# A change to a kernel

A Trainium2 kernel in raw Bass. Each change is traced through the code before it is run; then its result is given, and at the end why.

## The inputs

From the reference program:

~~~python
D_MODEL = 2048
BATCH = 1
SEQ = 256
DEPTH = 1
ATTN_WIDTH = D_MODEL // 2
CONV_WIDTH = D_MODEL - ATTN_WIDTH
D_MIX = ATTN_WIDTH + CONV_WIDTH
DIFF_HEAD_DIM = 64
N_DIFF_HEADS = ATTN_WIDTH // (2 * DIFF_HEAD_DIM)
CONV_KERNEL = 31
Q_BLOCK = 128
PEER_HEADS = 8
PEER_KEYS = 128
N_EXPERTS = PEER_KEYS * PEER_KEYS
PEER_TOPK = 16
PEER_KEY_DIM = 256
PEER_TOK_BLOCK = 64
EPS = 1e-6
IN_COLS = 3 * ATTN_WIDTH + 2 * CONV_WIDTH
kernel_name = "hybrid_diffattn_conformer_peer_block"
_drawn_inputs = setup_inputs
def setup_inputs(seed: int = 0) -> dict:
    key = jax.random.key(seed)
    ks = jax.random.split(key, 24)
    D = D_MODEL
    f32 = jnp.float32
    nrm = lambda k, shape, s: jax.random.normal(k, shape, f32) * s
    gain = lambda k, shape: 1.0 + nrm(k, shape, 0.05)
    return {
        "x": nrm(ks[0], (BATCH, SEQ, D), 1.0),
        "c": nrm(ks[1], (BATCH, D), 1.0),
        "w_ada": nrm(ks[2], (DEPTH, D, 6 * D), 0.2 * D ** -0.5),
        "b_ada": nrm(ks[3], (DEPTH, 6 * D), 0.01),
        "g_pre_mix": gain(ks[4], (DEPTH, D)),
        "g_post_mix": gain(ks[5], (DEPTH, D)),
        "g_pre_ffn": gain(ks[6], (DEPTH, D)),
        "g_post_ffn": gain(ks[7], (DEPTH, D)),
        "w_in": nrm(ks[8], (DEPTH, D, IN_COLS), D ** -0.5),
        "lambda_q1": nrm(ks[9], (DEPTH, DIFF_HEAD_DIM), 0.1),
        "lambda_k1": nrm(ks[10], (DEPTH, DIFF_HEAD_DIM), 0.1),
        "lambda_q2": nrm(ks[11], (DEPTH, DIFF_HEAD_DIM), 0.1),
        "lambda_k2": nrm(ks[12], (DEPTH, DIFF_HEAD_DIM), 0.1),
        "g_subln": gain(ks[13], (DEPTH, 2 * DIFF_HEAD_DIM)),
        "conv_w": nrm(ks[14], (DEPTH, CONV_KERNEL, CONV_WIDTH), CONV_KERNEL ** -0.5),
        "conv_b": nrm(ks[15], (DEPTH, CONV_WIDTH), 0.01),
        "conv_ln_g": gain(ks[16], (DEPTH, CONV_WIDTH)),
        "conv_ln_b": nrm(ks[17], (DEPTH, CONV_WIDTH), 0.01),
        "w_out": nrm(ks[18], (DEPTH, D_MIX, D), D_MIX ** -0.5),
        "peer_wq": nrm(ks[19], (DEPTH, D, PEER_HEADS * PEER_KEY_DIM), D ** -0.5),
        "peer_k1": nrm(ks[20], (DEPTH, PEER_KEYS, PEER_KEY_DIM // 2), (PEER_KEY_DIM // 2) ** -0.5),
        "peer_k2": nrm(ks[21], (DEPTH, PEER_KEYS, PEER_KEY_DIM // 2), (PEER_KEY_DIM // 2) ** -0.5),
        "peer_u": nrm(ks[22], (DEPTH, N_EXPERTS, D), D ** -0.5),
        "peer_v": nrm(ks[23], (DEPTH, N_EXPERTS, D), (PEER_HEADS * PEER_TOPK) ** -0.5),
    }
def setup_inputs(seed=0):
    import zlib
    import numpy as np
    out = dict(_drawn_inputs(seed))
    spreads = {}
    factors = {'g_pre_mix': 3.672,
     'g_post_mix': 4.355,
     'g_post_ffn': 8.0,
     'lambda_q1': 8.0,
     'lambda_k1': 8.0,
     'lambda_k2': 31.777,
     'g_subln': 5.113,
     'conv_b': 8.0,
     'conv_ln_g': 5.733,
     'conv_ln_b': 8.0,
     'lambda_q2': 2.778}
    for name, (base, spread) in spreads.items():
        noise = np.random.default_rng([zlib.crc32(name.encode()), seed]).standard_normal(out[name].shape)
        drawn = base * np.exp(spread * noise) if base else spread * noise
        out[name] = __import__('jax').numpy.asarray(drawn.astype(out[name].dtype))
    for name, factor in factors.items():
        out[name] = (out[name] * factor).astype(out[name].dtype)
    return out
~~~

## The kernel

This version passes the check below. Parts that the changes do not touch are left out, as marked.

~~~python
from contextlib import ExitStack
import math
import concourse.bass as bass
from concourse import mybir
P = 128
D = 2048
T = 256
KC = D // P
HEADS = 8
HEAD_DIM = 64
TAPS = 31
PAD = TAPS - 1
CONV_CHUNKS = 8
PEER_HEADS = 8
KEYS = 128
TOPK = 16
EPS = 1e-6
LAMBDA_INIT = 0.8 - 0.6 * math.exp(-0.3 * 0)
SCALE = 1.0 / math.sqrt(HEAD_DIM)
SLOPES = [2.0 ** (-8.0 * (h + 1.0) / HEADS) for h in range(HEADS)]
FAR = 1e30
LOWEST = -3e38
RAW = 4
WIDE = 8
UNIT = 1024
UCH = UNIT // P
BLOCKS = D // P
PAIRS = HEADS // 2
QK_BLOCKS = 4
SLOTS = 8
EXPERT_BLOCKS = KEYS
def at(i, step, first):
    return first if i is None else i * step + first
STEPS = {"w": 1, "p": 2, "a": 1, "g": 1}
class Phase:
    def __init__(self, before, n, pattern, group=None, row=0, ring=RAW):
        assert len(pattern) % ring == 0
        self.ring, self.before = ring, before
        self.landings = before.landings_end if before else [0] * WIDE
        self.landings_end = [k + (n * len(pattern) // ring if place < ring else 0)
                             for place, k in enumerate(self.landings)]
        self.n, self.pattern, self.group, self.row = n, pattern, group, row
        self.u = before.u_end if before else 0
        self.first = {k: before.end[k] if before else 0 for k in STEPS}
        self.per = len(pattern)
        self.each = {k: pattern.count(k) for k in STEPS}
        self.u_end = self.u + n * self.per
# ... lines 48 to 50 left out
    def nth(self, j):
        same = "ag" if self.pattern[j] in "ag" else "wp"
        return sum(k in same for k in self.pattern[:j])
    def landed(self, j, i):
        return at(i, 16 * (self.per // self.ring), 16 * (self.landings[j % self.ring] + j // self.ring + 1))
    def user_before(self, j):
        if j >= self.ring:
            return self, 0, j - self.ring
        ph = self.before
        while ph and j >= ph.ring:
            ph = ph.before
        return ph and (ph, ph.n - 1, ph.per - ph.ring + j)
    def halves(self, n):
        places = [j for j, k in enumerate(self.pattern) if k in "wp"]
        return places[2 * n:2 * n + 2]
    def done(self, j, i):
        kind = self.pattern[j]
        n = STEPS[kind]
        return at(i, n * self.each[kind], n * (self.first[kind] + self.pattern[:j].count(kind) + 1))
PH_WQ = Phase(None, BLOCKS // 4, "wwwwwwww")
PH_UP = Phase(PH_WQ, EXPERT_BLOCKS // 16, "wpwpa" * 4, 5)
PH_ROUTE = Phase(PH_UP, EXPERT_BLOCKS // 16, "w" * 16)
PH_DOWN = Phase(PH_ROUTE, EXPERT_BLOCKS // 8, "w" * 16)
LOADS = "aaw" * KC + "wawwawawwa" * PAIRS + "aaw" * KC
N_A, N_W = LOADS.count("a"), LOADS.count("w")
A_AT = [n for n, kind in enumerate(LOADS) if kind == "a"]
W_AT = [n for n, kind in enumerate(LOADS) if kind == "w"]
W_QKV, W_OUT = KC, KC + 6 * PAIRS
A_GATE, A_FFN = 2 * KC, 3 * KC
MIX_FIRST, MIX_SECOND = (0, 1, 4, 5), (2, 3, 6, 7)
B_UP = PH_UP.block
B_END = B_UP + EXPERT_BLOCKS
GROUPS = EXPERT_BLOCKS // 4
# ... lines 84 to 86 left out
ALU = mybir.AluOpType
ACT = mybir.ActivationFunctionType
AXX = mybir.AxisListType.X
def build_block(nc, x, c, c_row, w_ada, w_gate_f, b_cols, g_cols, rows, w_front, lambdas, g_subln, conv_w,
                conv_vecs, peer_wq, peer_keys, peer_u, peer_v, out):
    with ExitStack() as ctx:
        def sb(name, shape, dt=F32):
            return ctx.enter_context(nc.sbuf_tensor(name, shape, dt))
        def sem(name):
            return ctx.enter_context(nc.semaphore(name))
# ... lines 97 to 99 left out
        def region(start, *shape):
            n = int(math.prod(shape))
            v = big[:, start:start + n]
            if len(shape) == 2:
                v = v.rearrange("p (a b) -> p a b", b=shape[1])
            if len(shape) == 3:
                v = v.rearrange("p (a b c) -> p a b c", b=shape[1], c=shape[2])
            return v
# ... lines 108 to 125 left out
        o_n = region(24432, 2, T)
        conv_wt = region(24944, CONV_CHUNKS, TAPS)
        conv_v = region(25192, 3, CONV_CHUNKS)
        lam_in = region(25216, 4, HEAD_DIM)
        stat = region(25472, 2, T)
        acc_gate = region(25984, D)
        gate_row = region(28032, D)
        g_row = region(30080, D)
        keysT = region(32128, 2, KEYS)
        diag = region(32512, 2, P)
        ff_tok = region(18432, 2, D)
# ... lines 137 to 156 left out
        with nc.sbuf_tensor("early", [P, 6 * D], F32) as early:
# ... lines 158 to 161 left out
        w_hi = sb("w_hi", [P, 2, UNIT], F32R)
# ... lines 163 to 183 left out
        oh1 = oh[:, 0:2 * T].rearrange("p (a t k) -> p a t k", a=2, k=P)
        oh2 = oh[:, 2 * T:4 * T].rearrange("p (a t k) -> p a t k", a=2, k=P)
        gel_in = (oh[:, :].rearrange("p (a t) -> p a t", t=T), stage[:, :, :])
        tiny = sb("tiny", [P, 32])
        lam_sum, lam_exp, neg_lam = tiny[:, 0:2], tiny[:, 2:4], tiny[:, 4:5]
        mx = [tiny[:, 8:12], tiny[:, 12:16]]
        sums = [tiny[:, 16:20], tiny[:, 20:24]]
        rcp = [tiny[:, 24:28], tiny[:, 28:32]]
        ps = ctx.enter_context(nc.psum_tensor("ps", [P, 8, 512], F32))
        x_saved = nc.dram_tensor("x_saved", (P, 2 * D), F32, kind="Internal").ap()
        gate_saved = nc.dram_tensor("gate_saved", (1, D), F32, kind="Internal").ap()
        gel_saved = nc.dram_tensor("gel_saved", (GROUPS, P, 4 * T), F32, kind="Internal").ap()
        landed = [sem(f"landed{j}") for j in range(RAW)]
        slot_in = [sem(f"slot_in{j}") for j in range(SLOTS)]
        mod_used, w_used = sem("mod_used"), sem("w_used")
        c_in, x_in, small_in, bias_in, last_bias_in = (sem("c_in"), sem("x_in"), sem("small_in"), sem("bias_in"),
                                                       sem("last_bias_in"))
        hi_ready, lo_ready, split_used, ada_used = (sem("hi_ready"), sem("lo_ready"), sem("split_used"),
                                                    sem("ada_used"))
        lo_pool = sem("lo_pool")
        unit_done = {"w": lo_ready, "p": lo_pool, "a": ada_used}
        gemm_evac = sem("gemm_evac")
        consts, pool = sem("consts"), sem("pool")
        vec, s_first = sem("vec"), sem("s_first")
        silu_c = sem("silu_c")
        x_sq, x_var, x_root, x_diag, xn_ready = (sem("x_sq"), sem("x_var"), sem("x_root"), sem("x_diag"),
                                                 sem("xn_ready"))
        xn_put = sem("xn_put")
        mod_made, h_made_first = sem("mod_made"), sem("h_made_first")
        glu_done, sig_ready, glu_ready, tap = sem("glu_done"), sem("sig_ready"), sem("glu_ready"), sem("tap")
        qk_evac, v_evac = sem("qk_evac"), sem("v_evac")
        s_ready, s_read, neg_max, exp_done = sem("s_ready"), sem("s_read"), sem("neg_max"), sem("exp_done")
        a_ready, aT_ready, aT_copied = sem("a_ready"), sem("aT_ready"), sem("aT_copied")
        o_ready, o_ss, o_var, o_root, o_rcp = sem("o_ready"), sem("o_ss"), sem("o_var"), sem("o_root"), sem("o_rcp")
        on_ready, oT_ready, y_ready = sem("on_ready"), sem("oT_ready"), sem("y_ready")
# ... lines 219 to 225 left out
                                                     sem("x2_root"), sem("x2_diag"))
        turned, mod_f, h_hi, h_ready = sem("turned"), sem("mod_f"), sem("h_hi"), sem("h_ready")
        h_put = sem("h_put")
        x2_saved, x2_back = sem("x2_saved"), sem("x2_back")
        gate_f_sum, gate_f_made, gate_f_saved, gate_f_back = (sem("gate_f_sum"), sem("gate_f_made"),
                                                              sem("gate_f_saved"), sem("gate_f_back"))
        sc_ready, sc_copied = sem("sc_ready"), sem("sc_copied")
        gate_in, gate_exp, sel_ready, selT_ready, selT_copied = (sem("gate_in"), sem("gate_exp"),
                                                                 sem("sel_ready"), sem("selT_ready"),
                                                                 sem("selT_copied"))
        oh_ready, oh_used, w_evac = sem("oh_ready"), sem("oh_used"), sem("w_evac")
        gel_out = (sem("gel_out0"), sem("gel_out1"))
        gel_back = (sem("gel_back0"), sem("gel_back1"))
        at_made = sem("at_made")
        at_hi, at_lo = sem("at_hi"), sem("at_lo")
        f_sq, f_gated, f_var, f_root, out_ready, out_done = (sem("f_sq"), sem("f_gated"), sem("f_var"),
                                                             sem("f_root"), sem("out_ready"), sem("out_done"))
        N_SMALL = 9
        block = ctx.enter_context(nc.Block())
        def consumed(n):
            kind = LOADS[n]
            return (mod_used if kind == "a" else w_used), LOADS[:n + 1].count(kind)
        def arrived(n):
            return slot_in[n % SLOTS], 16 * (n // SLOTS + 1)
        def low_part(engine, ph, j, i):
            s = ph.s + ph.nth(j)
            engine.wait_ge(hi_ready, at(i, ph.s_per, s + 1))
            steps = STEPS[ph.pattern[j]]
            for n in range(steps):
                part = slice(n * UNIT // steps, (n + 1) * UNIT // steps)
                engine.tensor_tensor(w_lo[:, s % 2, part], ring[j % ph.ring][:, part],
                                     w_hi[:, s % 2, part].bitcast(F32), ALU.subtract)\
                    .then_inc(unit_done[ph.pattern[j]], 1)
        @block.sync
        def _(sp):
# ... lines 261 to 273 left out
            def bring(ph, i, w, block0=0, after=None):
                for j, kind in enumerate(ph.pattern):
# ... lines 276 to 285 left out
                    if after:
                        after(j, i)
            sp.dma_start(c_all, c_row.partition_broadcast(P)).then_inc(c_in, 16)
            for tt in range(2):
                sp.dma_start(x_tok[:, tt, :], x[tt]).then_inc(x_in, 16)
            for n, kind in enumerate(LOADS):
                if n >= SLOTS:
                    sp.wait_ge(*consumed(n - SLOTS))
                nth = LOADS[:n].count(kind)
                src = w_ada[nth] if kind == "a" else w_front[nth]
                sp.dma_start(slots[n % SLOTS], src).then_inc(slot_in[n % SLOTS], 16)
            for n in range(2):
                sp.wait_ge(*consumed(len(LOADS) - SLOTS + n))
            def gel_group(g, i):
                src = gel_saved[g] if i is None else gel_saved[bass.ds(i * 2 + g, 1)].rearrange("o p n -> (o p) n")
                sp.dma_start(gel_in[g % 2].rearrange("p a t -> p (a t)"), src).then_inc(gel_back[g % 2], 16)
# ... lines 302 to 314 left out
            def gel_next(j, i):
                if j in (3, 11):
                    g = 1 + j // 8
                    sp.wait_ge(at_made, at(i, 2, g - 1))
                    gel_group(g, i)
            def gel_last(j, i):
                if j == 3:
                    sp.wait_ge(at_made, GROUPS - 2)
                    gel_group(GROUPS - 1, None)
# ... lines 324 to 340 left out
        def _(gp):
# ... lines 342 to 359 left out
            gp.wait_ge(pool, 4)
            gp.dma_start(acc_gate[0:1, :], rows[0:1, :]).then_inc(bias_in, 16)
            gp.wait_ge(y_ready, PAIRS)
            gp.memset(acc_last, 0.0).then_inc(pool, 1)
            gp.wait_ge(pool, 5)
            gp.dma_start(acc_last[0:1, :], rows[1:2, :]).then_inc(last_bias_in, 16)
            with gp.Fori(0, PH_UP.n) as i:
                for j, kind in enumerate(PH_UP.pattern):
                    if kind == "p":
                        low_part(gp, PH_UP, j, i)
        @block.scalar
        def _(act):
            act.dma_start(cT[:, :], c).then_inc(c_in, 16)
            act.dma_start(b_col[:, :, :], b_cols).then_inc(small_in, 16)
            act.dma_start(g_col[:, :, :], g_cols).then_inc(small_in, 16)
            act.dma_start(lam_in, lambdas.partition_broadcast(P)).then_inc(small_in, 16)
            act.dma_start(gsub[:, :], g_subln).then_inc(small_in, 16)
            act.dma_start(conv_wt, conv_w).then_inc(small_in, 16)
            act.dma_start(conv_v, conv_vecs).then_inc(small_in, 16)
            act.dma_start(keysT[:, 0, :], peer_keys[0]).then_inc(small_in, 16)
            act.dma_start(keysT[:, 1, :], peer_keys[1]).then_inc(small_in, 16)
            act.dma_start(g_row, rows[2, :].partition_broadcast(P)).then_inc(small_in, 16)
            act.wait_ge(c_in, 32)
            act.activation(c_all, c_all, ACT.Silu).then_inc(silu_c, 1)
            act.activation(cT[:, :], cT[:, :], ACT.Silu).then_inc(silu_c, 1)
            act.wait_ge(lam_dots, 2)
            act.activation(lam_exp, lam_sum, ACT.Exp).then_inc(lam_e, 1)
            act.wait_ge(x_in, 32)
            for tt in range(2):
                act.activation(mg[:, tt, :], x_tok[:, tt, :], ACT.Square, accum_out=x_st[:, tt:tt + 1])\
                    .then_inc(x_sq, 1)
            act.wait_ge(x_var, 1)
            act.activation(x_st[:, :], x_st[:, :], ACT.Sqrt).then_inc(x_root, 1)
            for b in range(8):
                act.wait_ge(xn_ready, b + 1)
                act.activation(hT[:, 2 * b:2 * b + 2, :].rearrange("p a b -> p (a b)"), ps[:, b, :], ACT.Copy)\
                    .then_inc(xn_put, 1)
            for k in range(KC):
                act.wait_ge(xn_put, k // 2 + 1)
                act.wait_ge(mod_made, k + 1)
                act.activation(hT[:, k, :], hT[:, k, :], ACT.Identity, bias=modc[:, 0, k:k + 1],
                               scale=modc[:, 1, k:k + 1]).then_inc(h_made_first, 1)
            for ch in range(CONV_CHUNKS):
                if ch < 6:
                    act.wait_ge(glu_done, ch // 2 + 1)
                else:
                    act.wait_ge(w_used, KC)
                act.activation(sig[:, ch, :], ps[:, 4 + ch // 2, (ch % 2) * T:(ch % 2 + 1) * T], ACT.Sigmoid)\
                    .then_inc(sig_ready, 1)
            def put_qk(p, j):
                e = QK_BLOCKS * p + j
                act.wait_ge(w_used, W_QKV + 6 * p + j + 1)
                if p >= 2:
                    act.wait_ge(s_ready, 2 * p - 2)
                act.activation(qk[:, QK_BLOCKS * (p % 2) + j, :], ps[:, e % 2, 0:T], ACT.Copy).then_inc(qk_evac, 1)
            def put_v(p):
                act.wait_ge(w_used, W_QKV + 6 * p + 6)
                if p >= 2:
                    act.wait_ge(o_ready, 2 * p - 2)
                act.activation(v_tok[:, p % 2, :, :].rearrange("p a b -> p (a b)"), ps[:, 4, :], ACT.Copy)\
                    .then_inc(v_evac, 1)
            def exps(h):
                act.wait_ge(neg_max, h + 1)
                for m in range(2):
                    for qb, (a, b) in enumerate(((0, 128), (128, 384))):
                        done = act.activation(probs[:, h % 2, m, a:b], probs[:, h % 2, m, a:b], ACT.Exp,
                                              bias=mx[h % 2][:, 2 * m + qb:2 * m + qb + 1], scale=SCALE,
                                              accum_out=sums[h % 2][:, 2 * m + qb:2 * m + qb + 1])
                done.then_inc(exp_done, 1)
            def put_aT(h):
                act.wait_ge(aT_ready, h + 1)
                if h >= 2:
                    act.wait_ge(o_ready, h - 1)
                act.activation(aT[:, h % 2, :], ps[:, 6, 0:384], ACT.Copy).then_inc(aT_copied, 1)
            def head_squares(h):
                act.wait_ge(o_ready, h + 1)
                if h >= 2:
                    act.wait_ge(oT_ready, h // 2)
                for qb in range(2):
                    col = 2 * (h % 2) + qb
                    done = act.activation(o_n[:, h % 2, qb * P:(qb + 1) * P], ps[:, 7, col * P:(col + 1) * P], ACT.Square,
                                          accum_out=o_st[:, col:col + 1])
                done.then_inc(o_ss, 1)
            def head_norm(p):
                act.wait_ge(o_var, p + 1)
                act.activation(o_st[:, :], o_st[:, :], ACT.Sqrt).then_inc(o_root, 1)
                act.wait_ge(o_rcp, p + 1)
                for col in range(4):
                    done = act.activation(o_n[:, col // 2, (col % 2) * P:(col % 2 + 1) * P],
                                          ps[:, 7, col * P:(col + 1) * P], ACT.Copy, scale=o_st[:, col:col + 1])
                done.then_inc(on_ready, 1)
            def put_y(p):
                act.wait_ge(oT_ready, p + 1)
                act.activation(yT[:, 2 * p:2 * p + 2, :].rearrange("p a b -> p (a b)"), ps[:, 6, :], ACT.Copy,
                               scale=gsub[:, 0:1]).then_inc(y_ready, 1)
# ... lines 455 to 471 left out
                put_v(p)
            exps(HEADS - 1)
            put_aT(HEADS - 2)
            act.wait_ge(ln_cent, 1)
            act.activation(conv_sq, convT, ACT.Square).then_inc(ln_sq, 1)
            head_squares(HEADS - 2)
            put_aT(HEADS - 1)
            act.wait_ge(ln_var, 1)
            act.activation(stat[:, 1, :], stat[:, 1, :], ACT.Sqrt).then_inc(ln_root, 1)
            for ch in range(CONV_CHUNKS):
                act.wait_ge(ln_n, 1 + ch // 4)
                act.activation(convT[:, ch, :], convT[:, ch, :], ACT.Silu, bias=conv_v[:, 2, ch:ch + 1],
                               scale=conv_v[:, 1, ch:ch + 1]).then_inc(z_ready, 1)
            head_squares(HEADS - 1)
            head_norm(PAIRS - 1)
            put_y(PAIRS - 1)
            act.wait_ge(gate_made, 4)
            act.dma_start(g_row, rows[3, :].partition_broadcast(P)).then_inc(small_in, 16)
            def mix_squares(half):
                banks = (MIX_FIRST, MIX_SECOND)[half]
                act.wait_ge(w_used, W_OUT + 8 * half + 8)
                if half:
                    act.wait_ge(mix_sq, 4)
                for k, n in enumerate((2, 3, 0, 1)):
                    col = 2 * half + n % 2
                    if k >= 2:
                        act.wait_ge(mix_gated, 4 * half + k - 1)
                    act.activation(mix_junk[:, n * 512:(n + 1) * 512], ps[:, banks[n], :], ACT.Square,
                                   accum_out=m_ss[:, n // 2, col:col + 1]).then_inc(mix_sq, 1)
            def hi(ph, j, i):
                s = ph.s + ph.nth(j)
                act.wait_ge(landed[j % ph.ring], ph.landed(j, i))
                if s >= 2 or i is not None:
                    act.wait_ge(split_used, at(i, ph.s_per, s - 1))
                act.activation(w_hi[:, s % 2, :], ring[j % ph.ring], ACT.Copy).then_inc(hi_ready, 1)
            def wq_hi(u):
                hi(PH_WQ, u % PH_WQ.per, u // PH_WQ.per or None)
            mix_squares(0)
            for n in (2, 3):
                act.wait_ge(*consumed(len(LOADS) - SLOTS + n))
            wq_hi(0)
            wq_hi(1)
            mix_squares(1)
            act.wait_ge(mix_sq, 8)
            act.wait_ge(m_var, 1)
            act.activation(m_st[:, :], m_st[:, :], ACT.Sqrt).then_inc(m_root, 1)
            def x2_squares(n):
                act.wait_ge(x2_ready, n + 1)
                if n >= 2:
                    act.wait_ge(x2_sq, n - 1)
                act.activation(mix_junk[:, (n % 2) * UNIT:(n % 2 + 1) * UNIT], x_tok[:, n // 2, (n % 2) * UNIT:(n % 2 + 1) * UNIT], ACT.Square,
                               accum_out=x2_ss[:, n // 2, n % 2:n % 2 + 1]).then_inc(x2_sq, 1)
            def x2_sqrt(tt):
                act.wait_ge(x2_var, tt + 1)
                act.activation(x2_st[:, tt:tt + 1], x2_st[:, tt:tt + 1], ACT.Sqrt).then_inc(x2_root, 1)
            x2_squares(0)
            x2_squares(1)
# ... lines 529 to 536 left out
            def turned_chunk(k):
                return ps[:, MIX_FIRST[k % 4], 0:T]
            def high_chunk(k):
                act.wait_ge(turned, k + 1)
                act.activation(h_full[:, k, :], turned_chunk(k), ACT.Identity, bias=modc[:, 2, k:k + 1],
                               scale=modc[:, 3, k:k + 1]).then_inc(h_put, 1)
                act.wait_ge(h_put, k + 1)
                act.activation(a_hi[:, k, :], h_full[:, k, :], ACT.Copy).then_inc(h_hi, 1)
# ... lines 545 to 549 left out
            def put_q(blk):
                bank = (MIX_SECOND + MIX_FIRST)[blk // 2]
                act.activation(qT[:, blk, :], ps[:, bank, (blk % 2) * T:(blk % 2 + 1) * T], ACT.Copy)\
                    .then_inc(gemm_evac, 1)
            def copy_scores(k):
                n = (0, 1, 4, 5, 2, 3, 6, 7)[k]
                act.wait_ge(sc_ready, k + 1)
                act.activation(s_all[:, 2 * n:2 * n + 2, :],
                               ps[:, MIX_SECOND[k % 4], :].rearrange("p (a b) -> p a b", a=2), ACT.Copy)\
                    .then_inc(sc_copied, 1)
# ... lines 560 to 572 left out
            def whole(b0, i, per):
                act.wait_ge(split_used, at(i, 2 * per, 2 * b0 + 2))
            def gelu(b0, i, per):
                whole(b0, i, per)
                b = b0 - B_UP
                if b % 2 == 0 and (b >= 4 or i is not None):
                    act.wait_ge(gel_out[b // 2 % 2], at(i, 4 * per, 16 * (b // 4)))
                act.activation(stage[:, b % 4, :], ps[:, b0 % 2, 0:T], ACT.Gelu).then_inc(gemm_evac, 1)
            def save_pair(b, i, per):
                act.wait_ge(gemm_evac, at(i, per, B_UP + b + 1))
                half = b // 2 % 2
                cols = slice(half * 2 * T, (half + 1) * 2 * T)
                dst = gel_saved[b // 4, :, cols] if i is None else \
                    gel_saved[bass.ds(i * (per // 4) + b // 4, 1), :, cols].rearrange("o p n -> (o p) n")
                act.dma_start(dst, stage[:, 2 * half:2 * half + 2, :].rearrange("p a t -> p (a t)"))\
                    .then_inc(gel_out[half], 16)
            def put_weights(g, i):
                act.wait_ge(oh_used, at(i, 16, 2 * g + 2))
                act.activation(routed_by_token[:, bass.ds(at(i, 32, 4 * g), 4), :],
                               ps[:, 2 + g % 4, :].rearrange("p (a b) -> p a b", a=4), ACT.Copy).then_inc(w_evac, 1)
            def up_unit(ph, j, i, first=False):
                hi(ph, j, i)
                n, per = ph.nth(j), ph.s_per // 2
                m = n // 2
                if n % 2 and not (first and n == 1):
                    gelu(ph.block + m - 1, i, per)
                if n % 2 == 0 and m % 2 and not (first and m == 1):
                    save_pair(ph.block - B_UP + m - 2, i, per)
# ... lines 601 to 629 left out
            def high_group(g, i, made):
                act.wait_ge(at_made, made)
                b = 4 * (g % 2)
                act.activation(a_hi[:, b:b + 4, :], routed_v[:, bass.ds(at(i, 8, 4 * g), 4), :], ACT.Copy)\
                    .then_inc(at_hi, 1)
            def down(i, last=False):
                for j in range(PH_DOWN.per):
                    if i is not None or j >= 2:
                        hi(PH_DOWN, j, i)
                    if j % 8 == 5 and not (last and j > 8):
                        g = 1 + j // 8
                        high_group(g, i, at(i, 2, g + 1))
# ... lines 642 to 646 left out
            act.wait_ge(split_used, PH_DOWN.s)
            act.dma_start(gate_f, gate_saved[0, :].partition_broadcast(P)).then_inc(gate_f_back, 16)
            high_group(0, None, 1)
            down(None)
# ... lines 651 to 664 left out
        def _(pe):
# ... lines 666 to 694 left out
            for k in range(KC):
# ... lines 696 to 698 left out
                for ch in range(CONV_CHUNKS):
                    for b in (ch, 8 + ch):
                        done = pe.matmul(ps[:, b // 2, (b % 2) * T:(b % 2 + 1) * T],
                                         slots[n % SLOTS][:, b * P:(b + 1) * P], hT[:, k, :],
                                         start=k == 0 and b % 2 == 0, stop=k == KC - 1, skip_group_check=True)
                    if k == KC - 1 and ch in (1, 3, 5):
                        done.then_inc(glu_done, 1)
                done.then_inc(w_used, 1)
            def qk_block(p, j):
                e, n = QK_BLOCKS * p + j, W_AT[W_QKV + 6 * p + j]
                if e < 2:
                    pe.wait_ge(glu_ready, 2 * e + 2)
                else:
                    pe.wait_ge(qk_evac, e - 1)
                pe.wait_ge(*arrived(n))
                for kc in range(KC):
                    done = pe.matmul(ps[:, e % 2, 0:T], slots[n % SLOTS][:, kc * P:(kc + 1) * P], hT[:, kc, :],
                                     start=kc == 0, stop=kc == KC - 1)
                done.then_inc(w_used, 1)
            def v_half(p, half):
                n = W_AT[W_QKV + 6 * p + 4 + half]
                pe.wait_ge(*arrived(n))
                for k in range(KC // 2):
                    kc = half * (KC // 2) + k
                    for tt in range(2):
                        done = pe.matmul(ps[:, 4, tt * T:(tt + 1) * T], hT[:, kc, tt * P:(tt + 1) * P],
                                         slots[n % SLOTS][:, k * T:(k + 1) * T],
                                         start=kc == 0 and tt == 0, stop=kc == KC - 1, skip_group_check=True)
                done.then_inc(w_used, 1)
            def scores(h):
                pe.wait_ge(qk_evac, QK_BLOCKS * (h // 2 + 1))
                if h:
                    pe.wait_ge(s_read, h)
                place = QK_BLOCKS * (h // 2 % 2) + h % 2
                q, k = qk[:, place, :], qk[:, place + 2, :]
                for m in range(2):
                    r = slice(64 * m, 64 * m + 64)
                    pe.matmul(ps[:, 2 + m, 0:128], q[r, 0:128], k[r, 0:128], start=True, stop=True)
                    done = pe.matmul(ps[:, 2 + m, 128:384], q[r, 128:256], k[r, :], start=True, stop=True)
                done.then_inc(s_ready, 1)
            def turn_probs(h):
                pe.wait_ge(a_ready, h + 1)
                if h:
                    pe.wait_ge(aT_copied, h)
                if h % 2 == 0 and h:
                    pe.wait_ge(y_ready, h // 2)
                for j in range(3):
                    done = pe.transpose(ps[:, 6, j * P:(j + 1) * P], probs[:, h % 2, 0, j * P:(j + 1) * P],
                                        ident[:, :])
                done.then_inc(aT_ready, 1)
# ... lines 749 to 761 left out
            def turn_heads(p):
                pe.wait_ge(on_ready, p + 1)
                for col in range(4):
                    done = pe.transpose(ps[:, 6, col * P:(col + 1) * P],
                                        o_n[:, col // 2, (col % 2) * P:(col % 2 + 1) * P], ident[:, :])
                done.then_inc(oT_ready, 1)
# ... lines 768 to 789 left out
            def over_channels(src, bank):
                for ch in range(CONV_CHUNKS):
                    done = pe.matmul(ps[:, bank, 0:T], ones[:, :], src[:, ch, :], start=ch == 0,
                                     stop=ch == CONV_CHUNKS - 1)
                done.then_inc(ln_sum, 1)
            def mixed(place):
                if 6 <= place < 14:
                    return convT[:, place - 6, :]
                return yT[:, place if place < 6 else place - 8, :]
            def mix_step(half, j):
                n = W_AT[W_OUT + 8 * half + j]
                pe.wait_ge(*arrived(n))
                for k in range(2):
# ... lines 803 to 807 left out
                    for bank in range(4):
                        tt, cols = bank // 2, k * UNIT + (bank % 2) * 512
                        done = pe.matmul(ps[:, (MIX_FIRST, MIX_SECOND)[half][bank], :],
                                         mixed(place)[:, tt * P:(tt + 1) * P], slots[n % SLOTS][:, cols:cols + 512],
                                         start=place == 0, stop=place == KC - 1, skip_group_check=True)
                done.then_inc(w_used, 1)
# ... lines 814 to 844 left out
            def turned_chunk(k):
                return ps[:, MIX_FIRST[k % 4], 0:T]
            def turn_x2(k, tt):
                return pe.matmul(turned_chunk(k)[:, tt * P:(tt + 1) * P], x_tok[:, tt, k * P:(k + 1) * P],
                                 diag[:, tt, :], start=True, stop=True)
            def query_blocks(u):
                k, banks = u % KC, (MIX_SECOND, MIX_FIRST)[u // KC]
                pe.wait_ge(lo_ready, u + 1)
                for blk in range(8):
                    for m, (w, a) in enumerate(((w_hi, a_hi), (w_hi, a_lo), (w_lo, a_hi))):
                        done = pe.matmul(ps[:, banks[blk // 2], (blk % 2) * T:(blk % 2 + 1) * T],
                                         w[:, u % 2, blk * P:(blk + 1) * P], a[:, k, :],
                                         start=k == 0 and m == 0 and blk % 2 == 0, stop=k == KC - 1 and m == 2,
                                         skip_group_check=True)
                done.then_inc(split_used, 1)
# ... lines 860 to 874 left out
                    turn_x2(k + 2, 0)
                    turn_x2(k + 2, 1).then_inc(turned, 1)
                pe.wait_ge(h_ready, k + 1)
                query_blocks(k)
            def expert_scores(k):
                n = (0, 1, 4, 5, 2, 3, 6, 7)[k]
                for j in range(4):
                    r, half = 2 * n + j // 2, j % 2
                    tt, h = r // 8, r % 8
                    done = pe.matmul(ps[:, MIX_SECOND[k % 4], j * KEYS:(j + 1) * KEYS],
                                     qT[:, 2 * h + half, tt * P:(tt + 1) * P], keysT[:, half, :],
                                     start=True, stop=True)
                done.then_inc(sc_ready, 1)
            for u in range(KC, 2 * KC):
                query_blocks(u)
                if u == 2 * KC - 6:
                    pe.wait_ge(gemm_evac, 8)
                    pe.wait_ge(small_in, 16 * N_SMALL)
                    for k in range(4):
                        expert_scores(k)
            for n in range(PH_UP.s_per // 2):
                product(PH_UP, n, None)
                if n == 0:
                    pe.wait_ge(gemm_evac, BLOCKS)
                    pe.wait_ge(sc_copied, 4)
                    for k in range(4, 8):
                        expert_scores(k)
            with pe.Fori(1, PH_UP.n) as i:
                for n in range(PH_UP.s_per // 2):
                    product(PH_UP, n, i)
            pe.wait_ge(ada_used, PH_UP.end["a"])
            pe.wait_ge(last_bias_in, 16)
            for g in range(4):
                done = pe.matmul(ps[:, 4 + g, :], ones[:, :], acc_last[:, g * 512:(g + 1) * 512], start=True,
                                 stop=True)
            done.then_inc(gate_f_sum, 1)
            def weights(q, i):
                pe.wait_ge(oh_ready, at(i, 16, q + 1))
                if q % 2 == 0 and (i is not None or q >= 8):
                    pe.wait_ge(w_evac, at(i, 8, q // 2 - 3))
                for t in range(2):
                    place = (q % 2) * 2 + t
                    done = pe.matmul(ps[:, 2 + q // 2 % 4, place * P:(place + 1) * P], oh2[:, q % 2, t, :],
                                     oh1[:, q % 2, t, :], start=True, stop=True)
                done.then_inc(oh_used, 1)
            def turn_choice():
                pe.wait_ge(sc_copied, 8)
                pe.wait_ge(sel_ready, 1)
                for n, src in enumerate((idx1, idx2, gates)):
                    flat = src.rearrange("p r k -> p (r k)")
                    for tt in range(2):
                        done = pe.transpose(ps[:, 2 + n // 2, (n % 2) * T + tt * P:(n % 2) * T + (tt + 1) * P],
                                            flat[:, tt * P:(tt + 1) * P], ident[:, :])
                done.then_inc(selT_ready, 1)
            def ahead_first(u, i):
                if u == 4:
                    turn_choice()
                if u >= 8:
                    weights(2 * (u - 8), None)
                    weights(2 * (u - 8) + 1, None)
# ... lines 935 to 959 left out
        def _(dve):
            count = [0]
            def link(ins):
                count[0] += 1
                ins.then_inc(vec, 1)
                dve.wait_ge(vec, count[0])
            def bcast_t(v, n=KC):
                return v[:, None, :].to_broadcast([P, n, T])
            def lo(ph, j, i):
                low_part(dve, ph, j, i)
            def ada_step(ph, j, i, acc):
                nth, unit = ph.nth(j), ring[j % ph.ring]
                dve.wait_ge(landed[j % ph.ring], ph.landed(j, i))
                dst = acc[:, (nth % 2) * UNIT:(nth % 2 + 1) * UNIT]
                if nth >= 2 or i is not None:
                    dve.wait_ge(ada_used, at(i, ph.each["a"], ph.first["a"] + nth - 1))
                kc = at(i, ph.each["a"] // 2, ph.row + nth // 2)
                dve.scalar_tensor_tensor(dst, unit, cT[:, bass.ds(kc, 1)], dst, ALU.mult, ALU.add)\
                    .then_inc(ada_used, 1)
            def column_sum(nth):
                n, group, k = A_AT[nth], (nth // A_FFN) * 2 + nth % 2, (nth % A_FFN) // 2
                dve.wait_ge(*arrived(n))
                dve.tensor_tensor_reduce(slots[n % SLOTS], slots[n % SLOTS], c_all, 1.0, 0.0, ALU.mult, ALU.add,
                                         macc[:, group, k:k + 1]).then_inc(mod_used, 1)
            def gate_step(k):
                n = A_AT[A_GATE + k]
                dve.wait_ge(*arrived(n))
                if k == 0:
                    dve.wait_ge(bias_in, 16)
                else:
                    dve.wait_ge(mod_used, A_GATE + k)
                dve.scalar_tensor_tensor(acc_gate, slots[n % SLOTS], cT[:, k:k + 1], acc_gate, ALU.mult, ALU.add)\
                    .then_inc(mod_used, 1)
            def column_sums(a, b):
                for nth in range(a, b):
                    column_sum(A_FFN + nth)
            dve.wait_ge(small_in, 16 * N_SMALL)
            for n in range(2):
                link(dve.tensor_tensor(lam_in[:, 2 * n, :], lam_in[:, 2 * n, :], lam_in[:, 2 * n + 1, :], ALU.mult))
# ... lines 999 to 1022 left out
            def conv_taps(a, b):
                for step in range(a, b):
                    ch, j = 2 * (step // (2 * TAPS)) + step % 2, step % (2 * TAPS) // 2
                    if j == 0:
                        dve.tensor_scalar(convT[:, ch, :], upad[:, ch, 0:T], conv_wt[:, ch, 0:1],
                                          conv_v[:, 0, ch:ch + 1], ALU.mult, ALU.add).then_inc(tap, 1)
                    else:
                        dve.wait_ge(tap, step - 1)
                        dve.scalar_tensor_tensor(convT[:, ch, :], upad[:, ch, j:j + T], conv_wt[:, ch, j:j + 1],
                                                 convT[:, ch, :], ALU.mult, ALU.add).then_inc(tap, 1)
            s_read_m = (s_first, s_read)
# ... lines 1034 to 1047 left out
            def head_combine(h):
                p, r = probs[:, h % 2], rcp[h % 2]
                dve.wait_ge(exp_done, h + 1)
                link(dve.reciprocal(r, sums[h % 2]))
                link(dve.tensor_scalar(r[:, 2:4], r[:, 2:4], neg_lam, None, ALU.mult))
                for qb, (a, b) in enumerate(((0, 128), (128, 384))):
                    done = dve.tensor_scalar(p[:, 1, a:b], p[:, 1, a:b], r[:, 2 + qb:3 + qb], None, ALU.mult)
                link(done)
                for qb, (a, b) in enumerate(((0, 128), (128, 384))):
                    done = dve.scalar_tensor_tensor(p[:, 0, a:b], p[:, 0, a:b], r[:, qb:qb + 1], p[:, 1, a:b],
                                                    ALU.mult, ALU.add)
                done.then_inc(a_ready, 1)
            def heads_variance(p):
                dve.wait_ge(o_ss, 2 * p + 2)
                dve.tensor_scalar(o_st[:, :], o_st[:, :], 1.0 / P, EPS, ALU.mult, ALU.add).then_inc(o_var, 1)
            def heads_scale(p):
                dve.wait_ge(o_root, p + 1)
                dve.reciprocal(o_st[:, :], o_st[:, :]).then_inc(o_rcp, 1)
            for ch in range(CONV_CHUNKS):
                dve.wait_ge(sig_ready, ch + 1)
                dve.tensor_tensor(upad[:, ch, PAD:PAD + T], ps[:, ch // 2, (ch % 2) * T:(ch % 2 + 1) * T],
                                  sig[:, ch, :], ALU.mult).then_inc(glu_ready, 1)
            dve.wait_ge(glu_ready, CONV_CHUNKS)
            conv_taps(0, 22)
            gate_step(0)
            conv_taps(22, 42)
            gate_step(1)
            conv_taps(42, 62)
            gate_step(2)
            head_scores(0)
            gate_step(3)
            for p in range(1, PAIRS):
                t0, g0 = 2 * TAPS * p, 4 * p
                head_combine(2 * p - 2)
                head_scores(2 * p - 1)
                gate_step(g0)
                conv_taps(t0, t0 + 10)
                head_combine(2 * p - 1)
                conv_taps(t0 + 10, t0 + 24)
                gate_step(g0 + 1)
                heads_variance(p - 1)
# ... lines 1089 to 1121 left out
            for g in range(4):
                cols = slice(g * 512, (g + 1) * 512)
                dve.tensor_tensor(gate_row[:, cols], ps[:, MIX_SECOND[g], :], g_row[:, cols], ALU.mult)\
                    .then_inc(gate_made, 1)
            column_sums(13, 15)
            dve.wait_ge(gate_made, 4)
            def gate_mix(half):
                banks = (MIX_FIRST, MIX_SECOND)[half]
                dve.wait_ge(w_used, W_OUT + 8 * half + 8)
                for n in range(4):
                    cols = slice(half * UNIT + n % 2 * 512, half * UNIT + (n % 2 + 1) * 512)
                    if n >= 2:
                        dve.wait_ge(mix_sq, 4 * half + n - 1)
                    dve.tensor_tensor(mg[:, n // 2, cols], ps[:, banks[n], :], gate_row[:, cols], ALU.mult)\
                        .then_inc(mix_gated, 1)
# ... lines 1137 to 1142 left out
            def wq_lo(u):
                lo(PH_WQ, u % PH_WQ.per, u // PH_WQ.per or None)
# ... lines 1145 to 1147 left out
            def variance(st, done):
                dve.tensor_scalar(st, st, 1.0 / D, EPS, ALU.mult, ALU.add).then_inc(done, 1)
# ... lines 1150 to 1155 left out
            def residual(n):
                tt, half = n // 2, slice((n % 2) * UNIT, (n % 2 + 1) * UNIT)
                dve.scalar_tensor_tensor(x_tok[:, tt, half], mg[:, tt, half], m_st[:, tt:tt + 1],
                                         x_tok[:, tt, half], ALU.mult, ALU.add).then_inc(x2_ready, 1)
            def x2_variance(tt):
                dve.wait_ge(x2_sq, 2 * tt + 2)
                link(dve.tensor_tensor(x2_st[:, tt:tt + 1], x2_ss[:, tt, 0:1], x2_ss[:, tt, 1:2], ALU.add))
                variance(x2_st[:, tt:tt + 1], x2_var)
            def x2_diagonal(tt):
                dve.wait_ge(x2_root, tt + 1)
                link(dve.reciprocal(x2_st[:, tt:tt + 1], x2_st[:, tt:tt + 1]))
                dve.tensor_scalar(diag[:, tt, :], ident[:, :], x2_st[:, tt:tt + 1], None, ALU.mult)\
                    .then_inc(x2_diag, 1)
# ... lines 1169 to 1175 left out
            def low_chunk(k):
                dve.wait_ge(h_put, k + 1)
                dve.wait_ge(h_hi, k + 1)
                dve.tensor_tensor(a_lo[:, k, :], h_full[:, k, :], a_hi[:, k, :].bitcast(F32), ALU.subtract)\
                    .then_inc(h_ready, 1)
# ... lines 1181 to 1193 left out
                def chain(ins, before_max=False):
                    step[0] += 1
                    ins.then_inc(vec, 1)
                    dve.wait_ge(vec, at(i, 2 * CHAIN_STEPS, base + q * CHAIN_STEPS + step[0]))
                    if before_max:
                        dve.memset(tiny[:, 7:8], 0.0)
# ... lines 1200 to 1259 left out
            def one_hots(q, i):
                if i is not None or q >= 2:
                    dve.wait_ge(oh_used, at(i, 16, q - 1))
                dve.tensor_tensor(oh1[:, q % 2], iota[:, None, :].to_broadcast([P, 2, P]),
                                  sel_T[:, 0, bass.ds(at(i, 32, 2 * q), 2)].unsqueeze(2).to_broadcast([P, 2, P]),
                                  ALU.is_equal)
                for t in range(2):
                    token = bass.ds(at(i, 32, 2 * q + t), 1)
                    d = dve.tensor_scalar(oh2[:, q % 2, t, :], iota[:, :], sel_T[:, 1, token], sel_T[:, 2, token],
                                          ALU.is_equal, ALU.mult)
                d.then_inc(oh_ready, 1)
            dve.memset(tiny[:, 6:7], 0.0).then_inc(gate_in, 1)
            for j in range(2):
                lo(PH_ROUTE, j, None)
            dve.wait_ge(gate_exp, 1)
            link(dve.tensor_reduce(gate_sum, gates, AXX, ALU.add))
            link(dve.reciprocal(gate_sum, gate_sum))
            dve.tensor_tensor(gates, gates, gate_sum.unsqueeze(2).to_broadcast([P, 16, TOPK]), ALU.mult)\
                .then_inc(sel_ready, 1)
            for j in range(2, 4):
                lo(PH_ROUTE, j, None)
            dve.wait_ge(selT_ready, 1)
            dve.tensor_copy(sel_T[:, 0:2, :], ps[:, 2, :].rearrange("p (a b) -> p a b", a=2))
            link(dve.tensor_copy(sel_T[:, 2, :], ps[:, 3, 0:T]))
            dve.wait_ge(gate_f_sum, 1)
            for g in range(4):
                cols = slice(g * 512, (g + 1) * 512)
                dve.tensor_tensor(gate_row[:, cols], ps[:, 4 + g, :], g_row[:, cols], ALU.mult)\
                    .then_inc(gate_f_made, 1)
            for j in range(4, PH_ROUTE.per):
                if j >= 8:
                    one_hots(2 * (j - 8), None)
                    one_hots(2 * (j - 8) + 1, None)
                lo(PH_ROUTE, j, None)
            with dve.Fori(1, PH_ROUTE.n) as i:
                for j in range(PH_ROUTE.per):
                    one_hots(j, i)
                    lo(PH_ROUTE, j, i)
            def make_group(g, i, back):
                dve.wait_ge(gel_back[g % 2], back)
                dst = routed_v[:, bass.ds(at(i, 8, 4 * g), 4), :]
                dve.tensor_tensor(dst, dst, gel_in[g % 2], ALU.mult).then_inc(at_made, 1)
            def low_group(g, i):
                dve.wait_ge(at_hi, at(i, 2, g + 1))
                b = 4 * (g % 2)
                dve.tensor_tensor(a_lo[:, b:b + 4, :], routed_v[:, bass.ds(at(i, 8, 4 * g), 4), :],
                                  a_hi[:, b:b + 4, :].bitcast(F32), ALU.subtract).then_inc(at_lo, 1)
            def down(i, last=False):
                for j in range(PH_DOWN.per):
                    g = 1 + j // 8
                    if j % 8 == 5 and not (last and j > 8):
                        make_group(g, i, at(i, 16, 16 * (g // 2 + 1)))
                    if j % 8 == 7 and not (last and j > 8):
                        low_group(g, i)
                    if i is not None or j >= 2:
                        lo(PH_DOWN, j, i)
# ... lines 1316 to 1344 left out
CHAIN_STEPS = 14
def kernel(x, c, w_ada, b_ada, g_pre_mix, g_post_mix, g_pre_ffn, g_post_ffn, w_in, lambda_q1, lambda_k1,
           lambda_q2, lambda_k2, g_subln, conv_w, conv_b, conv_ln_g, conv_ln_b, w_out, peer_wq, peer_k1,
           peer_k2, peer_u, peer_v):
    import numpy as np
    import concourse.bacc as bacc
    from concourse.bass_utils import run_bass_kernel_spmd
    def columns(v):
        return np.asarray(v).reshape(-1, P).T
    def blocks(w):
        w = np.asarray(w)
        return w.reshape(KC, P, -1, P).transpose(2, 1, 0, 3).reshape(-1, P, D)
    ada = np.asarray(w_ada)[0].reshape(KC, P, 6, D)
    def by_column(group):
        return ada[:, :, group, :].reshape(D, D).T.reshape(KC, P, D)
# ... lines 1360 to 1372 left out
    arrays = {
# ... lines 1374 to 1381 left out
        "g_cols": np.ascontiguousarray(np.stack([columns(g) for g in (g_pre_mix, g_pre_ffn)], axis=1)),
        "rows": np.stack([b[2], b[5], np.asarray(g_post_mix)[0], np.asarray(g_post_ffn)[0]]),
        "w_front": np.concatenate([w[:, n_qkv:].reshape(KC, P, D), np.stack(qkv), mix]),
        "lambdas": np.stack([np.asarray(v)[0] for v in (lambda_q1, lambda_k1, lambda_q2, lambda_k2)]),
        "g_subln": np.ascontiguousarray(columns(g_subln)),
        "conv_w": np.ascontiguousarray(np.asarray(conv_w)[0].T.reshape(CONV_CHUNKS, P, TAPS).transpose(1, 0, 2)),
        "conv_vecs": np.ascontiguousarray(np.stack([columns(v) for v in (conv_b, conv_ln_g, conv_ln_b)], axis=1)),
        "peer_wq": np.ascontiguousarray(wq),
        "peer_keys": np.stack([np.asarray(k)[0].T for k in (peer_k1, peer_k2)]),
        "peer_u": np.ascontiguousarray(u).reshape(KEYS, P, D),
        "peer_v": np.asarray(peer_v)[0].reshape(KEYS, P, D),
    }
    nc = bacc.Bacc("TRN2", target_bir_lowering=False, num_devices=1)
    aps = {n: nc.dram_tensor("in_" + n, a.shape, mybir.dt.from_np(a.dtype), kind="ExternalInput").ap()
           for n, a in arrays.items()}
    out = nc.dram_tensor("out_0", (T, D), F32, kind="ExternalOutput").ap()
# ... lines 1398 to 1401 left out
~~~

## The check

Each version is built for the chip and then run in the instruction-level simulator with its race detector on. The run must end, and the outputs must be finite and agree with the reference within bounds. A version can fail by a data race, a semaphore race, a deadlock, NaN or inf, wrong values, a read of memory that it has not written, or a refusal by the build. The simulator fills memory that was never written with NaN and refuses most reads of bytes that still belong to an earlier tile.

## Change 1, to the kernel above

~~~diff
--- before.py
+++ after.py
@@ -507,8 +507,6 @@
             def wq_hi(u):
                 hi(PH_WQ, u % PH_WQ.per, u // PH_WQ.per or None)
             mix_squares(0)
-            for n in (2, 3):
-                act.wait_ge(*consumed(len(LOADS) - SLOTS + n))
             wq_hi(0)
             wq_hi(1)
             mix_squares(1)
~~~

### Trace

1. The diff has one hunk, in the ScalarE stream. It deletes the loop `for n in (2, 3): act.wait_ge(*consumed(len(LOADS) - SLOTS + n))` between `mix_squares(0)` and `wq_hi(0)`. The waits removed are on `mod_used` or `w_used`. The first accesses behind them are the ScalarE writes of `w_hi[:, 0, :]` and `w_hi[:, 1, :]`, with reads of `ring[0]` and `ring[1]`. No shape, bank or increment changes.

2. Which waits went: `LOADS` has 48 + 40 + 48 = 136 entries, and `SLOTS` is 8, so the loop named loads 130 and 131. The tail `"aaw" * KC` starts at 88. Load 130 is tail place 42, 42 % 3 = 0, an "a"; load 131 is place 43, also an "a". Earlier "a" loads number 32 + 16 = 48 before the tail. Load 130 is therefore a-number 76 and needs `mod_used` >= 77; load 131 needs 78. Their slots are 130 % 8 = 2 and 131 % 8 = 3.

3. Who uses those slots: `column_sum(76)` and `column_sum(77)`, that is column-sum offsets 28 and 29. The call is `dve.tensor_tensor_reduce(slots[n % SLOTS], slots[n % SLOTS], c_all, ...)`, which both reads and writes the slot in place on VectorE. Before it, the DMA of load 130 writes slot 2.

4. Does `w_hi` share bytes with slot 2? The slot and `ring` definitions fall in omitted lines. What is printed: `early` is `[P, 6 * D]` inside a `with`, and `w_hi = sb("w_hi", [P, 2, UNIT], F32R)` is allocated at the outer indentation, after that `with` ends, so its space can be `early`'s. Eight slots of D columns minus six leaves two, and four ring units of 1024 are also exactly two slots. SP waits on `consumed(len(LOADS) - SLOTS + n)` for n = 0, 1, the slots a ring would cover. `w_hi` is 2 x 1024 = 2048 columns, one slot, the next one. The layout fits `w_hi` on slot 2, with slot 3 next. This is an inference from the sizes, not a printed line.

5. Does the landing wait in `hi` close it? `hi(PH_WQ, 0, None)` waits `landed[0]` >= 16. SP issues ring loads after all LOADS and after `consumed(128)` and `consumed(129)`. Load 128 is tail place 40, an "a", number 75: `mod_used` >= 76. Load 129 is a "w": `w_used` >= 40 + 14 = 54. So landing shows `mod_used` at 76, one short of the 77 that frees slot 2. Part of `bring` is omitted, but the printed pre-wait stops there.

6. Does `split_used` close it? The condition is `if s >= 2 or i is not None`. For u = 0 and u = 1, s is 0 and 1 with i None, so no wait is made. Both writes of `w_hi` go out with only the landing.

7. Does `mix_squares(0)` close it? It waits `w_used` >= 48, a PE count, at load 111. It then waits `mix_gated` >= 1 and >= 2, from VectorE's `gate_mix(0)`. If that call came after column sum 28 in the VectorE stream, completion order would still need checking; if before, nothing is shown about it. `gate_mix` itself waits `w_used` >= 48 and can run as soon as half of the output product ends. The last printed sums before its definition are `column_sums(13, 15)`; the calls after it are in omitted lines. No printed line puts offset 28 before `gate_mix(0)`.

8. Timing on the likely order: `mod_used` reaching 76 lets SP issue the ring DMA while VectorE goes on to load 130. The Trainium skill gives about 2 us fixed cost for a DMA, and a 2048-element fp32 two-input VectorE operation at 1x takes about 2.3 us. An overlap is possible, and VectorE may also be held at other work between. Engines have independent streams ordered only by semaphores, so no queue order helps across ScalarE and VectorE.

9. Remaining places: deleting waits adds no cycle, since the increments of `mod_used` are untouched and monotonic; a hang is not created. `mix_squares(1)` after it waits `w_used` >= 56, `mix_sq` and `mix_gated`, all still met. The `w_lo` writes of the first units are VectorE's own, later in its stream; `lo` waits `hi_ready`, which ScalarE can now raise early.

10. Weighing: the ScalarE write of `w_hi` unit 0 lacks any printed ordering with the in-place column sum of load 130. The race detector is expected to report that pair first; wrong modulation sums would be the consequence. The remaining doubt lies in the omitted layout and the omitted place of `gate_mix(0)`. Forecast: a data race.

Verdict before the run: it fails with a data race (chance of passing: 13 in 100).

### Result

The version failed with a data race.

~~~text
RaceCondition: Single-core race (core 0)
WRITE(w_hi) without proper synchronization with prior op WRITE(early) which is DVE instruction #564, but this WRITE is only synchronized with DVE instructions through #563.
Prior Instruction I-7948 : DVE TENSOR_TENSOR_REDUCE wait:S[slot_in2]>=272 out=[dt.float32@early_set+8192:[[12288, 128], [1, 2048]], dt.float32@macc_set+46:[[64, 128], [1, 1]]] in=[dt.float32@early_set+8192:[[12288, 128], [1, 2048]], dt.float32@big_set+8192:[[32768, 128], [1, 2048]], 0, 1] isa_opcode=174 verify=True op_name=TENSOR_TENSOR_REDUCE rd1_en=True subdim=0 shape=CustomDveShape.TTSS imm2=0.0 row=1 perf_max=0 stateful=False 
Current Instruction I-1468 : ACT Activation wait:S[landed0]>=16 out=[dt.float32r@w_hi_set:[[2048, 128], [1, 1024]]] in=[dt.float32@raw_set:[[4096, 128], [1, 1024]], 0, 1, 0] func=ActivationFunctionType.Copy  update:S[hi_ready]++1
~~~

## Why change 1 failed

Another version passed the same check. Against the failing version (the hunks that bear on the fault; 8 others are left out):

~~~diff
--- before.py
+++ after.py
@@ -507,6 +508,8 @@
             def wq_hi(u):
                 hi(PH_WQ, u % PH_WQ.per, u // PH_WQ.per or None)
             mix_squares(0)
+            for n in (2, 3):
+                act.wait_ge(*consumed(len(LOADS) - SLOTS + n))
             wq_hi(0)
             wq_hi(1)
             mix_squares(1)
~~~

The dropped wait left an overlay unordered: `early` lives in a `with` and `w_hi = sb("w_hi", [P, 2, UNIT], F32R)` is allocated afterwards, and the message reports the two as conflicting. The prior instruction waits `slot_in2` >= 272 = 16 * 17, so it is load 130; its output `macc_set+46` is group 2, k 14, that is `column_sum(76)`, which increments `mod_used` to 77 and works in place on its slot.

`wq_hi(0)` waits only `landed[0]` >= 16, because `s >= 2 or i is not None` skips `split_used`. SP reaches the ring loads after `consumed(128)`, `mod_used` >= 76, and `consumed(129)`, `w_used` >= 54. That covers `column_sum(75)`, which fits "only synchronized with DVE instructions through #563"; #564 is the next sum. The rule is the message's: a write must be ordered after a prior write of the same bytes.

The restored loop waits `mod_used` >= 77 and 78. The increment sits on the reduce, so it fires on its completion: a cure for the reported pair. Whether any later access needs the 78 is not printed.

A chip is exposed too: the Trainium skill's overview says engines run in parallel, ordered only by semaphores, and unsynchronised access to the same memory is a real hazard. Overlap could spoil the sums or `w_hi`; not run.

The trace in hindsight. The forecast was right. Steps 5 and 6 decided it: landing proves `mod_used` 76, one short of 77, and `split_used` is skipped for the first two units. The message matches with load 130, `slot_in2` >= 272 and DVE #563 against #564.

Step 4 placed `w_hi` on slot 2 by sizes, since the `slots` definition is left out; the message settles that they conflict and puts slot 2 at column 8192 of `early`. Step 7 left the place of `gate_mix(0)` open; the result shows that it gives no order after #564. Step 10 names only wrong sums, but the in-place write could also spoil `w_hi`.

To carry over. When a change drops a wait before the first write of a buffer that may reuse freed space, find the last access of the old tenant and check that a remaining wait reaches that very count; here the landing wait stopped at 76 where 77 was needed.
